# Seven-product (Strassen-style) output projection for the last column group of the last layer, with a three-bank PSUM layout and a residual tail overlapped with the final product

A Trainium2 kernel in Tile, reviewed for correctness before it was run.

## The reference

~~~python
import jax, jax.numpy as jnp
from jax import lax
import numpy as np
D_MODEL = 2048
BATCH = 1
SEQ = 512
DEPTH = 2
D_MIX = D_MODEL
CONV_W = D_MIX // 4
CONV_K = 3
SB_HEADS = 8
SB_HD = 128
SB_W = SB_HEADS * SB_HD
SB_BLOCK = 128
GLA_HEADS = 4
GLA_W = D_MIX - CONV_W - SB_W
GLA_DV = GLA_W // GLA_HEADS
GLA_DK = GLA_DV // 2
GLA_LR = 16
GLA_TAU = 16.0
GLA_CHUNK = 64
EPS = 1e-6
IN_SPLITS = (CONV_W,) * 4 + (SB_W,) * 4 + (GLA_HEADS * GLA_DK,) * 2 + (GLA_W,) * 2 + (GLA_LR,)
N_IN = sum(IN_SPLITS)
kernel_name = "hybrid_conv_stickbreak_gla_parallel"
def _rmsnorm(x, g):
    xf = x.astype(jnp.float32)
    y = xf * lax.rsqrt(jnp.mean(xf * xf, axis=-1, keepdims=True) + EPS)
    return y * g.astype(jnp.float32)
def _short_conv(h, b_gate, c_gate, w, bias):
    u = c_gate * h
    y = lax.conv_general_dilated(
        u, w[:, None, :], window_strides=(1,), padding=[(CONV_K - 1, 0)],
        dimension_numbers=("NWC", "WIO", "NWC"), feature_group_count=CONV_W)
    return b_gate.astype(jnp.float32) * (y + bias).astype(jnp.float32)
def _stick_breaking(q, k, v):
    b, s, nh, hd = q.shape
    qh = q.transpose(0, 2, 1, 3) * (hd ** -0.5)
    kh = k.transpose(0, 2, 1, 3)
    vh = v.transpose(0, 2, 1, 3)
    kpos = jnp.arange(s)
    def block(i):
        start = i * SB_BLOCK
        qb = lax.dynamic_slice_in_dim(qh, start, SB_BLOCK, axis=2)
        z = jnp.einsum("bhqd,bhkd->bhqk", qb, kh)
        qpos = start + jnp.arange(SB_BLOCK)
        mask = kpos[None, :] < qpos[:, None]
        log_keep = jnp.where(mask, jax.nn.log_sigmoid(-z), 0.0)
        later = lax.cumsum(log_keep, axis=3, reverse=True) - log_keep
        w = jnp.where(mask, jnp.exp(jax.nn.log_sigmoid(z) + later), 0.0)
        return jnp.einsum("bhqk,bhkd->bhqd", w, vh)
    out = lax.map(block, jnp.arange(s // SB_BLOCK))
    return out.transpose(1, 0, 3, 2, 4).reshape(b, s, nh * hd)
def _gla(q, k, v, g):
    b, s, nh, dk = q.shape
    dv = v.shape[-1]
    nc = s // GLA_CHUNK
    q = q * (dk ** -0.5)
    def to_chunks(t):
        return t.reshape(b, nc, GLA_CHUNK, nh, t.shape[-1]).transpose(1, 0, 3, 2, 4)
    causal = jnp.tril(jnp.ones((GLA_CHUNK, GLA_CHUNK), dtype=bool))[:, :, None]
    def step(state, inp):
        qc, kc, vc, gc = inp
        cum = jnp.cumsum(gc, axis=2)
        o_inter = jnp.einsum("bhck,bhkv->bhcv", qc * jnp.exp(cum), state)
        diff = cum[:, :, :, None, :] - cum[:, :, None, :, :]
        decay = jnp.where(causal, jnp.exp(jnp.minimum(diff, 0.0)), 0.0)
        att = jnp.einsum("bhtk,bhsk,bhtsk->bhts", qc, kc, decay)
        o_intra = jnp.einsum("bhts,bhsv->bhtv", att, vc)
        last = cum[:, :, -1:, :]
        k_dec = kc * jnp.exp(last - cum)
        new_state = state * jnp.exp(last[:, :, 0, :, None]) + jnp.einsum("bhsk,bhsv->bhkv", k_dec, vc)
        return new_state, o_inter + o_intra
    init = jnp.zeros((b, nh, dk, dv), jnp.float32)
    _, o = lax.scan(step, init, (to_chunks(q), to_chunks(k), to_chunks(v), to_chunks(g)))
    return o.transpose(1, 0, 3, 2, 4).reshape(b, s, nh, dv)
def _layer(x, norm_g, w_in, conv_w, conv_b, sb_qn_g, sb_kn_g, gla_w_up, gla_b_up, gla_on_g, w_out):
    b, s, _ = x.shape
    h = _rmsnorm(x, norm_g).astype(x.dtype)
    proj = h @ w_in
    split_points = np.cumsum(IN_SPLITS)[:-1].tolist()
    (cv_h, cv_b, cv_c, cv_g,
     sb_q, sb_k, sb_v, sb_g,
     gl_q, gl_k, gl_v, gl_g, gl_lr) = jnp.split(proj, split_points, axis=-1)
    f32 = jnp.float32
    y_conv = _short_conv(cv_h, cv_b, cv_c, conv_w, conv_b) * jax.nn.silu(cv_g.astype(f32))
    q = _rmsnorm(sb_q.reshape(b, s, SB_HEADS, SB_HD), sb_qn_g)
    k = _rmsnorm(sb_k.reshape(b, s, SB_HEADS, SB_HD), sb_kn_g)
    v = sb_v.reshape(b, s, SB_HEADS, SB_HD).astype(f32)
    y_sb = _stick_breaking(q, k, v) * jax.nn.silu(sb_g.astype(f32))
    g = jax.nn.log_sigmoid((gl_lr @ gla_w_up + gla_b_up).astype(f32)) / GLA_TAU
    o = _gla(gl_q.reshape(b, s, GLA_HEADS, GLA_DK).astype(f32),
             gl_k.reshape(b, s, GLA_HEADS, GLA_DK).astype(f32),
             gl_v.reshape(b, s, GLA_HEADS, GLA_DV).astype(f32),
             g.reshape(b, s, GLA_HEADS, GLA_DK))
    y_gla = _rmsnorm(o, gla_on_g).reshape(b, s, GLA_W) * jax.nn.silu(gl_g.astype(f32))
    mix = jnp.concatenate([y_conv, y_sb, y_gla], axis=-1).astype(x.dtype)
    return x + mix @ w_out
def setup_inputs(seed: int = 0) -> dict:
    key = jax.random.key(seed)
    ks = jax.random.split(key, 12)
    f32 = jnp.float32
    n = lambda k, shape: jax.random.normal(k, shape, f32)
    x = n(ks[0], (BATCH, SEQ, D_MODEL))
    norm_g = 1.0 + 0.02 * n(ks[1], (DEPTH, D_MODEL))
    w_in = n(ks[2], (DEPTH, D_MODEL, N_IN)) * D_MODEL ** -0.5
    conv_w = n(ks[3], (DEPTH, CONV_K, CONV_W)) * CONV_K ** -0.5
    conv_b = 0.02 * n(ks[4], (DEPTH, CONV_W))
    sb_qn_g = 1.0 + 0.02 * n(ks[5], (DEPTH, SB_HD))
    sb_kn_g = 1.0 + 0.02 * n(ks[6], (DEPTH, SB_HD))
    gla_w_up = n(ks[7], (DEPTH, GLA_LR, GLA_HEADS * GLA_DK)) * GLA_LR ** -0.5
    gla_b_up = 0.02 * n(ks[8], (DEPTH, GLA_HEADS * GLA_DK))
    gla_on_g = 1.0 + 0.02 * n(ks[9], (DEPTH, GLA_DV))
    w_out = n(ks[10], (DEPTH, D_MIX, D_MODEL)) * (D_MIX ** -0.5) * 0.5
    return {"x": x, "norm_g": norm_g, "w_in": w_in, "conv_w": conv_w, "conv_b": conv_b,
            "sb_qn_g": sb_qn_g, "sb_kn_g": sb_kn_g, "gla_w_up": gla_w_up, "gla_b_up": gla_b_up,
            "gla_on_g": gla_on_g, "w_out": w_out}
def reference(x, norm_g, w_in, conv_w, conv_b, sb_qn_g, sb_kn_g, gla_w_up, gla_b_up, gla_on_g, w_out):
    h = x
    for l in range(DEPTH):
        h = _layer(h, norm_g[l], w_in[l], conv_w[l], conv_b[l], sb_qn_g[l], sb_kn_g[l],
                   gla_w_up[l], gla_b_up[l], gla_on_g[l], w_out[l])
    return h
_drawn_inputs = setup_inputs
def setup_inputs(seed=0):
    import zlib
    import numpy as np
    out = dict(_drawn_inputs(seed))
    spreads = {}
    factors = {'norm_g': 4.135,
     'conv_b': 26.472,
     'sb_qn_g': 35.278,
     'sb_kn_g': 35.661,
     'gla_b_up': 63.602,
     'gla_on_g': 64.0}
    for name, (base, spread) in spreads.items():
        noise = np.random.default_rng([zlib.crc32(name.encode()), seed]).standard_normal(out[name].shape)
        drawn = base * np.exp(spread * noise) if base else spread * noise
        out[name] = __import__('jax').numpy.asarray(drawn.astype(out[name].dtype))
    for name, factor in factors.items():
        out[name] = (out[name] * factor).astype(out[name].dtype)
    return out
~~~

## The kernel before

This version passed the check below.

Parts that the change does not touch are left out, as marked.

~~~python
import concourse.bass as bass
import concourse.tile as tile
from concourse import bass_isa, mybir
from concourse._compat import with_exitstack
F32 = mybir.dt.float32
F16 = mybir.dt.float16
BF16 = mybir.dt.bfloat16
I32 = mybir.dt.int32
U8 = mybir.dt.uint8
AF = mybir.ActivationFunctionType
ALU = mybir.AluOpType
AX = mybir.AxisListType
LNEXP = "natural_log_exp_and_others"
PSUM = bass.MemoryType.PSUM
DRAM = bass.MemoryType.DRAM
P = 128
EPS = 1e-6
TAU = 16.0
XBITS = 7.0
RED = bass_isa.ReduceOp
CV_H, CV_B, CV_C, CV_G = 0, 512, 1024, 1536
SB_Q, SB_K, SB_V, SB_G = 2048, 3072, 4096, 5120
GL_Q, GL_K, GL_V, GL_G, GL_LR = 6144, 6400, 6656, 7168, 7680
QUICK = ((3, 4, 5, 6), (3, 4, 5, 6))
QUICK_IN = ("conv c 1", "gla gate 1", "conv g 1", "conv g 0", "conv c 0") + tuple(f"{n} {j}" for n in "gqk" for j in range(4))
AHEAD = (8, 17, 21)
TWICE = ("wm", "wgm", "wq", "ws", "wp", "vu", "bm", "bsmix", "gsmix", "lr", "xr0", "xrm", "xrt", "xtot", "xrstd", "xrs", "qz")
CHUNKS = ((((3, 0), (2, 512)), (3, 2)), (((1, 0), (0, 256)), (1, 0)))
@with_exitstack
def hybrid_trunk(ctx, tc, x, norm_g, w_in, conv_w, conv_b, sb_qn_g, sb_kn_g,
                 gla_w_up, gla_b_up, gla_on_g, w_out, out):
    nc = tc.nc
    V, S, G, T = nc.vector, nc.scalar, nc.gpsimd, nc.tensor
    depth, D = norm_g.shape
    seq = x.shape[1]
    KT = D // P
    NT = seq // P
    HK = KT // 2
    GW = 256
    LR = 16
    GX = GW + LR
    NG = D // GW
    const = ctx.enter_context(tc.tile_pool(name="const", bufs=1))
    stage = ctx.enter_context(tc.tile_pool(name="stage", bufs=2))
    wpool = ctx.enter_context(tc.tile_pool(name="wpool", bufs=3))
    big = ctx.enter_context(tc.tile_pool(name="big", bufs=2))
    work = ctx.enter_context(tc.tile_pool(name="work", bufs=2))
    small = ctx.enter_context(tc.tile_pool(name="small", bufs=2))
    psp = ctx.enter_context(tc.tile_pool(name="psp", bufs=3, space=PSUM))
    psz = ctx.enter_context(tc.tile_pool(name="psz", bufs=2, space=PSUM))
    psm = ctx.enter_context(tc.tile_pool(name="psm", bufs=1, space=PSUM))
    dram = ctx.enter_context(tc.tile_pool(name="dram", bufs=1, space=DRAM))
    uid = [0]
    def nm(s):
        uid[0] += 1
        return f"{s}_{uid[0]}"
    def sm(n, tag, bufs=None):
        return small.tile([P, n], F32, tag=tag, name=nm(tag), bufs=bufs or 1 + (tag in TWICE))
    def wk(shape, tag, bufs=None, dt=F32):
        return work.tile(shape, dt, tag=tag, name=nm(tag), bufs=bufs)
    def newbig(tag, shape, dt, side):
        return big.tile(shape, dt, tag=f"big{side}", name=nm(tag))
    def bank(pool, tag):
        return pool.tile([P, 512], F32, tag=tag, name=nm("ps" + tag))
    def bank2():
        return psz.tile([P, 2, 512], F32, tag="z", name=nm("psz"))
    S.preload_act_table_set(LNEXP)
    xin = x.rearrange("b s d -> (b s) d")
    xs = dram.tile([seq, D], F32, tag="xs", name="xs")
    xt = [newbig("x", [P, 2, D], F32, 1) for _ in range(2)]
    def xload(t):
        nc.sync.dma_start(xt[t // 2][:, t % 2, :], xin[t * P:(t + 1) * P, :])
    grow = wk([4, D // 4], "e")
    nc.sync.dma_start(grow, norm_g[0].rearrange("(r c) -> r c", r=4))
    ngr = const.tile([P, depth, KT], F32, tag="ngr", name="ngr")
    S.dma_start(ngr, norm_g.rearrange("l (p k) -> p l k", k=KT))
# ... lines 77 to 79 left out
    ones = const.tile([P, 1], F32, tag="ones", name="ones")
    V.memset(ones, 1.0)
    epst = const.tile([P, 1], F32, tag="epst", name="epst")
# ... lines 83 to 91 left out
    ident = const.tile([P, P], F32, tag="ident", name="ident")
    V.tensor_scalar(ident, colno, pno, None, ALU.is_equal)
    HT = P // 2
    LEV = [64, 32, 16, 8, 4, 2, 1, 0]
    masks = const.tile([P, len(LEV) - 1, NT, P // 2], U8, tag="masks", name="masks")
    mdiag = const.tile([P, P], U8, tag="mdiag", name="mdiag")
# ... lines 98 to 110 left out
    avg = const.tile([P, 1], F32, tag="avg", name="avg")
    G.memset(avg, 1.0 / P)
    HT = P // 2
# ... lines 114 to 118 left out
    NP = depth * (12 + 4 + 1 + 1 + 2 + 1)
# ... lines 120 to 134 left out
    par = const.tile([P, NP], F32, tag="par", name="par")
    def pcol(k, i):
        return par[:, base[k] + i:base[k] + i + 1]
    def allmax(src, n, tag):
        gm = sm(n, tag + "gm")
        G.partition_all_reduce(gm, src, P, RED.absmax)
        return gm
    def pow2(dst, m, lift, tag):
# ... lines 143 to 147 left out
    def order(a, b):
        tc.add_manual_dep(a.ins, b.ins.name, mybir.DependencyInfo(
            mybir.DependencyClass.NoSync, mybir.DependencyReason.DATA), reason="order")
    def rsqrt(dst, src, scale, n, tag):
        r0 = sm(n, tag + "r0")
        ln = S.activation(r0, src, AF.Ln, scale=scale, bias=epst)
        if tables:
            order(ln, tables[-1])
        S.activation(r0, r0, AF.Exp, scale=-0.5)
        m = sm(n, tag + "rm")
        V.tensor_scalar(m, src, scale, EPS, ALU.mult, ALU.add)
        t = sm(n, tag + "rt")
        V.scalar_tensor_tensor(t, r0, -0.5, r0, ALU.mult, ALU.mult)
        V.tensor_tensor(t, t, m, ALU.mult)
        V.scalar_tensor_tensor(dst, t, 1.5, r0, ALU.add, ALU.mult)
    def rsqrt_bits(m, tag):
        n = m.shape[-1]
        r = sm(n, tag + "r0")
        V.tensor_scalar(r.bitcast(I32), m.bitcast(I32), -0.5, float(0x5F375A86), ALU.mult, ALU.add)
        t = sm(n, tag + "rt")
        for i in range(3):
            V.tensor_tensor(t, r, r, ALU.mult)
# ... lines 170 to 172 left out
    identb = const.tile([P, P], BF16, tag="identb", name="identb")
# ... lines 174 to 190 left out
    xun = const.tile([P, depth], F32, tag="xun", name="xun")
    kg = const.tile([P, depth, P], F32, tag="kg", name="kg")
    zun = const.tile([P, depth], F32, tag="zun", name="zun")
    nzun = const.tile([P, depth], F32, tag="nzun", name="nzun")
    nbu = const.tile([P, depth, 2], F32, tag="nbu", name="nbu")
    onmax = const.tile([P, depth], F32, tag="onmax", name="onmax")
    gmx = sm(depth, "gu")
    gain_bits(0)
    V.tensor_reduce(gmx, ngr, AX.X, ALU.max, apply_absolute_value=True)
    gps = bank(psm, "m")
    T.transpose(gps[:depth, :P], gmx, ident)
    gtop = sm(depth + 1, "gtop")
# ... lines 203 to 210 left out
    xsc = const.tile([P, depth], F32, tag="xsc", name="xsc")
# ... lines 212 to 214 left out
    for lift in range(2):
        inoff.append(const.tile([P, depth], F32, tag=f"inoff{lift}", name=f"inoff{lift}"))
# ... lines 217 to 219 left out
    cmask = const.tile([P, P], BF16, tag="cmask", name="cmask")
    V.tensor_scalar(cmask, colno, pno, -1e30, ALU.is_ge, ALU.mult)
    heads = const.tile([P, 2], F16, tag="heads", name="heads")
    for h in range(2):
        V.tensor_scalar(heads[:, h:h + 1], pno, 63.5, None, ALU.is_gt if h else ALU.is_lt)
    def layer_consts():
        pps = bank(psm, "m")
        T.transpose(pps[:, :NP], prow, ident[:NP, :NP])
        V.tensor_copy(par, pps[:, :NP])
# ... lines 229 to 245 left out
    names = []
    def spec(name, l, src, cols):
        if name in (QUICK[l] if src is w_out else QUICK_IN):
            quick.add(len(specs))
        specs.append((l, src, cols))
        names.append(str(name))
    for l in range(depth):
        for name, cols in (("gla v 0", [(GL_V, GW)]), ("gla v 1", [(GL_V + GW, GW), (GL_LR, LR)]),
                           ("gla q", [(GL_Q, GW)]), ("gla k", [(GL_K, GW)]),
                           ("gla gate 0", [(GL_G, GW)]), ("gla gate 1", [(GL_G + GW, GW)])):
            spec(name, l, w_in, cols)
        def conv(j):
            for n, c0 in (("h", CV_H), ("c", CV_C), ("g", CV_G), ("b", CV_B)):
# ... lines 259 to 263 left out
        conv(1)
        for gi in range(NG):
            spec(gi, l, w_out, [(gi * GW, GW)])
    mixun = {}
    loaded = {}
# ... lines 269 to 272 left out
    def fetch(i, behind=None):
        l, src, cols = specs[i]
        queue = nc.gpsimd if i > 2 else nc.sync
        staged[i] = st = []
        whole[i] = stage.tile([P, KT, GW], F32, tag="st", name=nm("st"))
        for h in range(2):
            s_ = whole[i][:, h * HK:(h + 1) * HK, :]
            c0 = cols[0][0]
            load = queue.dma_start(s_, src[l, h * HK * P:(h + 1) * HK * P, c0:c0 + GW].rearrange(
                "(k p) n -> p k n", p=P), max_dma_last_dim=1024)
            if behind is not None:
                order(load, behind)
            st.append(s_)
        if len(cols) > 1:
            c0, w = cols[1]
            narrow[i] = wk([P, KT, w], "kT")
            nc.sync.dma_start(narrow[i], src[l, :, c0:c0 + w].rearrange("(k p) n -> p k n", p=P))
    def early(i):
        return i in quick and specs[i][1] is not w_out
    def wmax(i, h):
        if h == 0:
# ... lines 294 to 343 left out
    def whi0(h, q, eng):
        if q == 0:
            wh = wpool.tile([P, HK, GX], F16, tag="wh", name=nm("wh"))
            wl = wpool.tile([P, HK, GX], F16, tag="wl", name=nm("wl"))
# ... lines 348 to 355 left out
    def whi(i, h):
        wh = wpool.tile([P, HK, GX], F16, tag="wh", name=nm("wh"))
        wl = wpool.tile([P, HK, GX], F16, tag="wl", name=nm("wl"))
# ... lines 359 to 368 left out
    def squares(i, mm):
        with tc.high_priority():
            for h in range(2):
                a = wmax(i, h)
                if not h:
                    order(a, mm)
                if ksq:
# ... lines 376 to 389 left out
    def wsums(i):
# ... lines 391 to 393 left out
        for _ in range(3):
            a = [wpool.tile([P, HK, GX], F16, tag=t, name=nm(t)).rearrange("p k c -> p (k c)") for t in ("wh", "wl")]
# ... lines 396 to 399 left out
        def split(b, n):
# ... lines 401 to 403 left out
            return hi
        if specs[i][1] is w_out:
            split(b11, 0)
            V.tensor_tensor(b11, b11, b12, ALU.add)
# ... lines 408 to 427 left out
    def weights():
        i = cursor[0]
        cursor[0] += 1
        held = names[i][:2] == "v " or names[i] == "conv h 1"
        if i + 2 < len(specs) and not held:
            with tc.high_priority():
                fetch(i + 2)
        assert not hooks
        def first(mm):
            squares(i + 1, mm)
            if held:
                with tc.high_priority():
                    fetch(i + 2, added[0])
        if i and i + 1 < len(specs):
            hooks.extend([first, lambda mm: parts_of(i + 1, mm)])
        return loaded.pop(i)
# ... lines 444 to 447 left out
    for dst, ap in rows:
        nc.sync.dma_start(dst, ap)
    ssq = sm(NT * 3, "ssq").rearrange("p (t g) -> p t g", g=3)
    xscale = {}
# ... lines 452 to 473 left out
    def xlow(t, h, dst, on_pe):
        ps = xps.pop((t, h))
        xh, xl = (a[:, t, h * HK:(h + 1) * HK, :] for a in dst)
        if not on_pe:
            V.tensor_tensor(xl, ps, xh, ALU.subtract)
            return
        for i in range(0, HK, 4):
            T.matmul(ps[:, i:i + 4, :], negi, xh[:, i:i + 4, :], start=False, stop=True, skip_group_check=True)
        S.activation(xl, ps, AF.Copy)
    def xprep(l, t, dst):
        xnorm(l, t)
        for h in range(2):
            xgain(t, h)
            if t:
                xhigh(t, h, dst)
                xlow(t, h, dst, False)
                continue
            xv = xt[t // 2][:, t % 2, h * (D // 2):(h + 1) * (D // 2)]
# ... lines 492 to 494 left out
            for i in range(2):
                nc.sync.dma_start_transpose(dst[i][:, t, h * HK:(h + 1) * HK, :], parts[:, i])
    def halves(tag, side):
        return [newbig(tag, [P, NT, KT, P], F16, side) for _ in range(2)]
    mix = halves("x", 0)
    mixd = [dram.tile([P, 2 * NT, KT, P], F16, tag=f"mixd{l}", name=f"mixd{l}") for l in range(depth)]
# ... lines 501 to 528 left out
    xsquare(2)
    xlow(1, 0, mix, False)
    xlow(1, 1, mix, False)
    xnorm(0, 2)
    xgain(2, 0)
# ... lines 534 to 540 left out
    xgain(3, 1)
    xlow(2, 0, mix, False)
    xlow(2, 1, mix, False)
    wmax(1, 1)
    wscale(1)
    xhigh(3, 0, mix)
    xhigh(3, 1, mix)
    whi(1, 0)
    xlow(3, 0, mix, False)
    xlow(3, 1, mix, False)
    wlo(1, 0)
    whi(1, 1)
    wlo(1, 1)
    byhand.__exit__(None, None, None)
    for l in range(depth):
        last = l == depth - 1
        xh, xl = mix
        def project_cols():
            w, u = weights()
            ps = [bank(psp, "p") for _ in range(2)]
            for h in range(2):
                wh, wl = w[h]
                for c, o in enumerate(ps):
                    cs = slice(c * P, (c + 1) * P)
                    for kk in range(HK):
                        k = h * HK + kk
                        st_ = (h == 0 and kk == 0)
                        en = (h == 1 and kk == HK - 1)
                        T.matmul(o, wh[:, kk, cs], xh[:, :, k, :], start=st_, stop=False)
                        T.matmul(o, wh[:, kk, cs], xl[:, :, k, :], start=False, stop=False)
                        mm = T.matmul(o, wl[:, kk, cs], xh[:, :, k, :], start=False, stop=en)
                        if not h and not c and kk in (0, HK - 1):
                            hook(mm)
            lastmm[0] = mm
            return ps, u
        def tok_mm(o, ah, al, w, t, k, n, st_, en):
            wh, wl = w[k // HK]
            kk = k % HK
            T.matmul(o, ah[:, t, k, :], wh[:, kk, :n], start=st_, stop=False, skip_group_check=True)
            T.matmul(o, ah[:, t, k, :], wl[:, kk, :n], start=False, stop=False, skip_group_check=True)
            return T.matmul(o, al[:, t, k, :], wh[:, kk, :n], start=False, stop=en, skip_group_check=True)
        def project_toks(ah, al, late=()):
            w, u = weights()
            ps = [bank(psp, "p") for _ in range(2)]
            rounds = [[k for k in range(h * HK, (h + 1) * HK) if k not in late] for h in range(2)] + [list(late)]
            lastk = [q for q in rounds if q][-1][-1]
            for ks in rounds:
                for t in range(NT):
                    o = ps[t // 2][:, (t % 2) * GW:(t % 2 + 1) * GW]
                    for k in ks:
                        mm = tok_mm(o, ah, al, w, t, k, GW, k == 0 and t % 2 == 0, k == lastk)
                        if not t and k == 0 or t == 1 and k == rounds[0][-1]:
                            hook(mm)
            return ps, u
        def sums_of(src, parts, room):
            def do(f, *a):
                steps.append(f(*a))
            for t in range(2):
                (h11, h12), (h21, h22), (l11, l12), (l21, l22) = (
                    (a[:, q, 0::2, :], a[:, q, 1::2, :]) for a in src for q in (t, t + 2))
                def put(n, a):
                    hi, lo = (p_[:, t] for p_ in parts[n])
                    S.activation(hi, a, AF.Copy)
                    do(V.tensor_tensor, lo, a, hi, ALU.subtract)
                e, g, f = room(t)
                do(V.tensor_tensor, f, h22, l22, ALU.add)
                do(V.tensor_tensor, e, h21, f, ALU.subtract)
                do(V.tensor_tensor, e, e, l21, ALU.add)
                do(V.tensor_tensor, g, h11, e, ALU.subtract)
                do(V.tensor_tensor, g, g, l11, ALU.add)
                put(0, g)
                do(V.tensor_tensor, f, g, f, ALU.subtract)
                put(3, f)
                put(1, e)
                do(V.tensor_tensor, e, h12, g, ALU.subtract)
                do(V.tensor_tensor, e, e, l12, ALU.add)
                put(2, e)
            return parts
        def msums():
            parts = [[wk([P, 2, HK, P], tag, bufs, F16) for _ in range(2)] for tag, bufs in
                     (("zw", None), ("v", None), ("th", 2))]
            parts.append([wk([P, 2, HK, P], tag, 1, F16) for tag in ("raw", "qp")])
            if last:
                free = [a[:, n] for a in [newbig("x", [P, 4, HK, P], F32, 1) for _ in range(2)] for n in range(3)]
                return sums_of(mix, parts, lambda t: free[3 * t:3 * t + 3])
            return sums_of(mix, parts, lambda t: [wk([P, HK, P], tag) for tag in ("g", "g", "kT")])
        def xsums():
            parts = []
            for _ in range(2):
                a = newbig("s", [P, 4, 2, HK, P], F16, 1 - l)
                parts.extend([a[:, 2 * n], a[:, 2 * n + 1]] for n in range(2))
            return sums_of((xh, xl), parts, lambda t: [wk([P, HK, P], tag) for tag in ("zw", "zw", "g")])
        def project_quick(src, sums, y, cols):
            (w11, wT2, w22, wT3, w21, wt1, wT4), u = weights()
            (pa, pb), (pd, pf) = ([bk[:, n * GW:(n + 1) * GW] for n in range(2)]
                                  for bk in [bank(psp, "p") for _ in range(2)])
            a11, a12, a22 = ([a[:, 2 * r:2 * r + 2, c::2, :] for a in src] for r, c in ((0, 0), (0, 1), (1, 1)))
            s_, a21_22, a12_s, a11_21 = sums
            def prod(o, w, a, start, stop=False):
                for t in range(1 if cols else 2):
                    for kk in range(HK):
                        for i, (p_, q_) in enumerate(((0, 0), (0, 1), (1, 0))):
                            st_ = start and t == kk == i == 0
                            en = stop and kk == HK - 1 and i == 2
                            if cols:
                                mm = T.matmul(o, w[q_][:, kk, :], a[p_][:, :, kk, :], start=st_, stop=en,
                                              skip_group_check=True)
                            else:
                                mm = T.matmul(o[:, t * P:(t + 1) * P], a[p_][:, t, kk, :], w[q_][:, kk, :], start=st_,
                                              stop=en, skip_group_check=True)
                            if start and t == kk == 0 and i == 2 and o is pa:
                                hook(mm)
                return mm
            y11, y12, y21, y22 = (
                y[:, c, r * GW:(r + 1) * GW] if cols else y[:, 2 * r:2 * r + 2, c * P:(c + 1) * P]
                for r in range(2) for c in range(2))
            za, zb, zd, zf = (a if cols else a.rearrange("p (t c) -> p t c", c=P) for a in (pa, pb, pd, pf))
            prod(pa, w11, a11, True)
            hook(prod(pb, wT2, s_, False))
            S.activation(y12, za, AF.Copy)
            V.tensor_tensor(y21, zb, y12, ALU.subtract)
            prod(pf, w22, a12_s, True)
            prod(pd, wT3, a11_21, False)
            S.activation(y22, zd, AF.Copy)
            prod(pa, w21, a12, False)
            prod(pb, wt1, a21_22, False, True)
            S.activation(y11, za, AF.Copy)
            V.tensor_tensor(y12, zb, y12, ALU.subtract)
            V.tensor_tensor(y22, y12, y22, ALU.subtract)
            lastmm[0] = prod(pd, wT4, a22, False, True)
            V.tensor_tensor(y12, zf, y12, ALU.add)
            yield 0, u
            V.tensor_tensor(y21, zd, y21, ALU.subtract)
            yield 2, u
        def project(cols, dst):
            if cursor[0] not in quick:
                return project_cols() if cols else project_toks(xh, xl)
            y = dst()
            for _, u in project_quick((xh, xl), insums, y, cols):
                pass
            if cols:
                return [y[:, c, :] for c in range(2)], u
            return [y[:, 2 * b:2 * b + 2, :].rearrange("p a c -> p (a c)") for b in range(2)], u
        def project_by_token(ah, al, n):
            w, u = weights()
            ps = []
            for t in range(NT):
                o = bank(psp, "p")
                for i, (a_, part) in enumerate(((ah, 0), (al, 0), (ah, 1))):
                    for k in range(KT):
                        mm = T.matmul(o[:, :n], a_[:, t, k, :], w[k // HK][part][:, k % HK, :n],
                                      start=i == 0 and k == 0, stop=i == 2 and k == KT - 1)
                        if not t and (not i and not k or i == 2 and k == KT - 1):
                            hook(mm)
                ps.append(o)
                yield t, o, u
        def project_gate(mx=None, logistic=False, room=None):
            g = []
            def dst():
                g.append(room or wk([P, 2, seq], "g"))
                return g[0]
            ps, u = project(True, dst)
            quick_ = bool(g)
            g = dst() if not quick_ else g[0]
            top = sm(2, "gtop2") if mx is not None else None
            for c in range(2):
                y = g[:, c, :]
                if logistic:
                    a = wk([P, seq], "ga") if quick_ else y
                    tables.append(S.activation(a, ps[c], AF.Sigmoid, scale=u))
                    for b in tables[-9:-1]:
                        order(tables[-1], b)
                    if mx is None:
                        V.scalar_tensor_tensor(y, ps[c], u, a, ALU.mult, ALU.mult)
                    else:
# ... lines 716 to 723 left out
                tables.append(S.activation(a, a, AF.Exp))
                if mx is None:
                    V.tensor_tensor(y, y, a, ALU.mult)
                else:
                    V.tensor_tensor_reduce(y, y, a, 1.0, 0.28, ALU.mult, ALU.max, top[:, c:c + 1])
            if mx is not None:
                V.tensor_tensor(mx, top[:, :1], top[:, 1:], ALU.max)
            return g, u
# ... lines 732 to 740 left out
        def mixsplit(k, y, s_, dead):
# ... lines 742 to 750 left out
            V.scalar_tensor_tensor(lo, y3, s_, hi, ALU.mult, ALU.subtract)
            if not mix:
                nc.gpsimd.dma_start(mixd[l][:, :, k, :], hl.rearrange("p i t c -> p (i t) c"))
        def mixload():
            mix.extend(halves("m", 1 - l))
            for ks in (slice(0, 2), slice(4, 10), slice(12, KT)):
                assert all(k in split for k in range(ks.start, ks.stop))
                for i in range(2):
                    order(nc.sync.dma_start(mix[i][:, :, ks, :], mixd[l][:, i * NT:(i + 1) * NT, ks, :]), lastmm[0])
        gv = [wk([P, 2, NT, GW], "v", dt=F16) for _ in range(2)]
        gu = sm(2, "gu")
# ... lines 762 to 770 left out
        wup = wk([LR, 2 * P], "ga")
        nc.sync.dma_start(wup, gla_w_up[l])
        w3 = wk([LR, 3, 2 * P], "za", dt=BF16)
        wst = wk([P, 2 * P], "kT", dt=BF16)
# ... lines 775 to 778 left out
        for b in range(0, 8, 3):
            for i in range(min(3, 8 - b)):
                nc.sync.dma_start(wst[(b + i) * LR:(b + i + 1) * LR, :], w3[:, i, :])
        tp = bank(psm, "m")
        lr3 = wk([P, NT, 8, LR], "qT", dt=BF16)
        for t, o, u in project_by_token(xh, xl, GX):
# ... lines 785 to 798 left out
        for p in range(2):
            gp = bank(psm, "m")
            T.matmul(gp, wst[:, p * P:(p + 1) * P], lrT, start=True, stop=True)
            bcol = par[:, base["bu"] + 2 * l + p:base["bu"] + 2 * l + p + 1]
# ... lines 803 to 872 left out
        for p in range(2):
# ... lines 874 to 921 left out
            for two, bias in ((0, (nT[:, p, 0:1], None, nT[:, p, 2:3], None)),
# ... lines 923 to 925 left out
                for t in range(NT):
# ... lines 927 to 929 left out
                    S.activation(et, Pp[:, tsl[t]], AF.Exp, scale=(-1.0 if tgt else 1.0) / TAU,
                                 bias=bias[t] if bias[t] is not None else 0.0)
                    V.scalar_tensor_tensor(et, et, 1.0, (q_ if tgt else k_)[:, tsl[t]], ALU.min, ALU.mult)
                split_src(e[:, 0, :], lambda a: a[:, :256], two)
# ... lines 934 to 949 left out
            for hh in range(2):
# ... lines 951 to 956 left out
                for i, (cs, t, a) in enumerate(seqmm):
                    for n, (vi, ai) in enumerate(((0, 0), (0, 1), (1, 0))):
                        T.matmul(ops_[:, cs], gv[p][:, vi, t, hh * P:(hh + 1) * P], a[ai], start=i == n == 0,
                                 stop=i == len(seqmm) - 1 and n == 2, skip_group_check=True)
            def norm(hh, p=p, ops2=ops2):
                ops_ = ops2[:, hh, :]
                sq = wk([P, seq], "e")
                S.activation(sq, ops_, AF.Square, scale=gu[:, p:p + 1])
                ms = bank(psm, "m")
                T.matmul(ms, avg.to_broadcast([P, P]), sq, start=True, stop=True)
                r_ = wk([P, seq], "e")
# ... lines 968 to 977 left out
            norms.extend([lambda f=norm: f(0), lambda f=norm: f(1)])
            while not p and norms:
                norms.pop(0)()
        def weight_ratio():
# ... lines 982 to 1019 left out
        def conv_out(j, y, room, then=lambda: None):
# ... lines 1021 to 1032 left out
            for c in range(2):
                V.scalar_tensor_tensor(y[:, c, :], ps[c], u, y[:, c, :], ALU.mult, ALU.mult)
            if not j:
                s_ = mixscale(j, limit(bound[:, 0:1]), "c")
            for c in range(2):
# ... lines 1038 to 1043 left out
        def attend(j, qT, kT, qz, vh, vl, vu, g, s_):
            th = [None, None]
            def scores(hh):
                th[hh] = wk([P, 2, 10, P], "th", 2, F16)
                for n, (qtiles, _) in enumerate(CHUNKS):
                    zw = sum((t + 1) * P for t, _ in qtiles)
                    z = bank2().rearrange("p a c -> p (a c)")
                    for t, o in qtiles:
                        for i, (a_, b_) in enumerate(((0, 0), (0, 1), (1, 0))):
                            T.matmul(z[:, o:o + (t + 1) * P], qT[:, a_, t, hh, :], kT[:, b_, :t + 1, hh, :],
                                     start=i == 0 and o % 512 == 0, stop=i == 2, skip_group_check=True)
                    d0, d1 = sorted(o // P + t for t, o in qtiles)
                    zd = z.rearrange("p (b c) -> p b c", c=P)[:, d0:d1 + 1:d1 - d0, :]
                    V.tensor_tensor(zd, zd, cmask.rearrange("p (o c) -> p o c", o=1).to_broadcast([P, 2, P]), ALU.add)
                    a = wk([P, 896], "za")
                    parts = a.bitcast(F16)
# ... lines 1060 to 1074 left out
                    for i, part in enumerate((wh, wl)):
                        nc.sync.dma_start_transpose(th[hh][:, i, 7 * n:7 * n + zw // P, :], part)
            def values(hh):
                hs = slice(hh * P, (hh + 1) * P)
                op = bank(psm, "m").rearrange("p (t c) -> p t c", c=P)
                y = wk([P, NT, P], "e")
                for n, (qtiles, cols) in enumerate(CHUNKS):
                    at = {t: 7 * n + o // P for t, o in qtiles}
                    top, q0 = max(at), min(at)
                    for kt in range(top + 1):
                        ts_ = [t for t in cols if t >= kt]
                        first = at[ts_[0]] + kt
                        step = at[cols[1]] - at[cols[0]]
                        c0 = 2 * n + cols.index(ts_[0])
                        for i, (a_, b_) in enumerate(((vh, 0), (vh, 1), (vl, 0))):
                            T.matmul(op[:, c0:c0 + len(ts_), :], a_[:, kt, hs],
                                     th[hh][:, b_, first:first + (len(ts_) - 1) * step + 1:step, :],
                                     start=n == i == kt == 0, stop=n == 1 and i == 2 and kt == top,
                                     skip_group_check=True)
                V.scalar_tensor_tensor(y, op[:, ::-1, :], vu[:, 1:2], g[:, hh, :].rearrange("p (t c) -> p t c", c=P),
# ... lines 1095 to 1097 left out
        for j in range(4):
            bm = sm(2, "bm")
            ps, u = project(False, lambda: wk([P, NT, GW], "kT"))
            vhl = wk([P, 2, NT, GW], "v", dt=F16)
            vh, vl = vhl[:, 0], vhl[:, 1]
# ... lines 1103 to 1118 left out
            for n in range(2):
                raw = []
                def dst():
                    raw.append(wk([P, NT, GW], *(("kT",) if n else ("raw", 1))))
                    return raw[0]
                ps, u = project(False, dst)
                copied = bool(raw)
                if not copied:
                    raw.append(wk([P, NT, GW], "raw", 1))
                raw = raw[0]
                for b in range(2):
                    rb = raw[:, 2 * b:2 * b + 2, :]
                    if not copied:
                        S.activation(rb, ps[b].rearrange("p (a c) -> p a c", a=2), AF.Copy)
                    e = wk([P, 2 * GW], "e")
# ... lines 1134 to 1141 left out
                r8 = raw.rearrange("p a (h c) -> p (a h) c", c=P)
                if not n:
                    qu = sm(1, "qu")
                    V.tensor_scalar(qu, u, nzun[:, l:l + 1], 2.0 ** 25, ALU.mult, ALU.mult)
# ... lines 1146 to 1158 left out
                                       ALU.mult, ALU.subtract)
                nT_ = wk([P, 2, NT, 2, P], "kT" if n else "qT", dt=F16)
                for i in range(2):
                    nc.sync.dma_start_transpose(nT_[:, i].rearrange("p t h c -> p (t h) c"), parts[:, i])
                qkT.append(nT_)
                go()
            attend(j, *qkT, qz, vh, vl, vu, g, s_)
        conv_out(1, *conv_in(1, go), go)
        while later:
            go()
        if not last:
            back = S.preload_act_table_set(LNEXP)
            order(back, tables[-1])
            tables.append(back)
        if not last:
            xt = [newbig("x", [P, 2, D], F32, l) for _ in range(2)]
            ssq = sm(NT * 3, "ssq").rearrange("p (t g) -> p t g", g=3)
        res_src = xin if l == 0 else xs
        steps, out_ = [], {}
        mh, ml = mix
        def finish(gi, t, n, ps, u, rt, ot):
            cs = slice(gi * GW, (gi + 1) * GW)
            dst = ot[:, t:t + n, :] if last else xt[t // 2][:, t % 2:t % 2 + n, cs]
            out_.setdefault(gi, []).append(
                V.scalar_tensor_tensor(dst, ps.rearrange("p (a c) -> p a c", c=GW)[:, :n, :], u, rt[:, t:t + n, :],
                                       ALU.mult, ALU.add))
            to = out[0] if last else xs
            nc.sync.dma_start(to[t * P:(t + n) * P, cs].rearrange("(t p) c -> p t c", p=P), dst)
            if not last and gi >= 5:
                a = gi if gi > 5 else 0
                for i in range(t, t + n):
                    S.activation(junk((gi + 1 - a) * GW), xt[i // 2][:, i % 2, a * GW:(gi + 1) * GW], AF.Square,
                                 accum_out=ssq[:, i, gi - 5:gi - 4])
        for gi in range(NG):
            rt = wk([P, NT, GW], "qT")
            S.dma_start(rt, res_src[:, gi * GW:(gi + 1) * GW].rearrange("(t p) c -> p t c", p=P))
            ot = wk([P, NT, GW], "kT") if last else None
            if gi == 1:
                sums = msums()
                for a in steps[AHEAD[0]:]:
                    order(a, out_[0][1])
            if gi == 2:
                for n in range(2):
                    for a in steps[AHEAD[1 + n]:]:
                        order(a, out_[1][n])
            if gi in QUICK[l]:
                y = wk([P, NT, GW], "g")
                for t, u in project_quick(mix, sums, y, False):
                    finish(gi, t, 2, y[:, t:t + 2, :].rearrange("p a c -> p (a c)"), u, rt, ot)
                if gi == max(QUICK[l]) and not last:
                    gb = gains(l + 1)
            elif gi == NG - 1:
                for t, o, u in project_by_token(mh, ml, GW):
                    finish(gi, t, 1, o[:, :GW], u, rt, ot)
                    if not last:
                        with tc.high_priority():
                            xprep(l + 1, t, mix)
            else:
                ps, u = project_toks(mh, ml, (11, 2, 3) if not gi else ())
                for b in range(2):
                    finish(gi, 2 * b, 2, ps[b], u, rt, ot)
_INS = ["x", "norm_g", "w_in", "conv_w", "conv_b", "sb_qn_g", "sb_kn_g",
        "gla_w_up", "gla_b_up", "gla_on_g", "w_out"]
_OUTS = [((1, 512, 2048), "float32")]
def kernel(**inputs):
    import numpy as _np
    import concourse.bacc as _bacc
    import concourse.tile as _tile
    from concourse import mybir as _mybir
    from concourse.bass_utils import run_bass_kernel_spmd as _run
    nc = _bacc.Bacc("TRN2", target_bir_lowering=False, num_devices=1)
    arrays, args = {}, []
    for name in _INS:
        a = _np.ascontiguousarray(inputs[name])
        arrays[f"in_{name}_dram"] = a
        args.append(nc.dram_tensor(f"in_{name}_dram", a.shape, _mybir.dt.from_np(a.dtype), kind="ExternalInput").ap())
    for i, (shape, dtype) in enumerate(_OUTS):
        dt = _mybir.dt.from_np(_np.dtype(dtype))
        args.append(nc.dram_tensor(f"out_{i}_dram", shape, dt, kind="ExternalOutput").ap())
    with _tile.TileContext(nc, schedule_with_timeline_sim=True) as tc:
        hybrid_trunk(tc, *args)
    r = _run(nc, [arrays], core_ids=[0])
    got = tuple(r.results[0][f"out_{i}_dram"] for i in range(len(_OUTS)))
    return got[0]
~~~

## The change

The last `w_out` group of layer 1 moves from the plain per-token projection to the seven-product scheme that groups 3 to 6 already use, so the kernel ends with less matmul work. To shorten the tail, the four accumulators are spread over three PSUM banks, so the `pf` result can be read without sharing a bank with the last product in `pd`. An `end` callback writes the upper half of the tokens and pre-combines the residual with the finished terms before the last product. Only one fused multiply-subtract per token tile and its store then remain after the last matmul.

~~~diff
--- before.py
+++ after.py
@@ -20,9 +20,9 @@
 RED = bass_isa.ReduceOp
 CV_H, CV_B, CV_C, CV_G = 0, 512, 1024, 1536
 SB_Q, SB_K, SB_V, SB_G = 2048, 3072, 4096, 5120
 GL_Q, GL_K, GL_V, GL_G, GL_LR = 6144, 6400, 6656, 7168, 7680
-QUICK = ((3, 4, 5, 6), (3, 4, 5, 6))
+QUICK = ((3, 4, 5, 6), (3, 4, 5, 6, 7))
 QUICK_IN = ("conv c 1", "gla gate 1", "conv g 1", "conv g 0", "conv c 0") + tuple(f"{n} {j}" for n in "gqk" for j in range(4))
 AHEAD = (8, 17, 21)
 TWICE = ("wm", "wgm", "wq", "ws", "wp", "vu", "bm", "bsmix", "gsmix", "lr", "xr0", "xrm", "xrt", "xtot", "xrstd", "xrs", "qz")
 CHUNKS = ((((3, 0), (2, 512)), (3, 2)), (((1, 0), (0, 256)), (1, 0)))
@@ -629,12 +629,13 @@
             for _ in range(2):
                 a = newbig("s", [P, 4, 2, HK, P], F16, 1 - l)
                 parts.extend([a[:, 2 * n], a[:, 2 * n + 1]] for n in range(2))
             return sums_of((xh, xl), parts, lambda t: [wk([P, HK, P], tag) for tag in ("zw", "zw", "g")])
-        def project_quick(src, sums, y, cols):
+        def project_quick(src, sums, y, cols, end=None):
             (w11, wT2, w22, wT3, w21, wt1, wT4), u = weights()
-            (pa, pb), (pd, pf) = ([bk[:, n * GW:(n + 1) * GW] for n in range(2)]
-                                  for bk in [bank(psp, "p") for _ in range(2)])
+            banks = [bank(psp, "p") for _ in range(3 if end else 2)]
+            pa, pb, pd, pf = ([bk[:, n * GW:(n + 1) * GW] for bk in banks for n in range(2)] if not end else
+                              [banks[i][:, n * GW:(n + 1) * GW] for i, n in ((0, 0), (0, 1), (1, 0), (2, 0))])
             a11, a12, a22 = ([a[:, 2 * r:2 * r + 2, c::2, :] for a in src] for r, c in ((0, 0), (0, 1), (1, 1)))
             s_, a21_22, a12_s, a11_21 = sums
             def prod(o, w, a, start, stop=False):
                 for t in range(1 if cols else 2):
@@ -666,8 +667,14 @@
             prod(pb, wt1, a21_22, False, True)
             S.activation(y11, za, AF.Copy)
             V.tensor_tensor(y12, zb, y12, ALU.subtract)
             V.tensor_tensor(y22, y12, y22, ALU.subtract)
+            if end:
+                V.tensor_tensor(y12, zf, y12, ALU.add)
+                end(u, None)
+                prod(pd, wT4, a22, False, True)
+                end(u, zd)
+                return
             lastmm[0] = prod(pd, wT4, a22, False, True)
             V.tensor_tensor(y12, zf, y12, ALU.add)
             yield 0, u
             V.tensor_tensor(y21, zd, y21, ALU.subtract)
@@ -1200,9 +1207,22 @@
             if gi == 2:
                 for n in range(2):
                     for a in steps[AHEAD[1 + n]:]:
                         order(a, out_[1][n])
-            if gi in QUICK[l]:
+            if gi in QUICK[l] and gi == NG - 1:
+                y = wk([P, NT, GW], "g")
+                def end(u, z):
+                    if z is None:
+                        finish(gi, 0, 2, y[:, :2, :].rearrange("p a c -> p (a c)"), u, rt, ot)
+                        V.scalar_tensor_tensor(ot[:, 2:, P:], y[:, 2:, P:], u, rt[:, 2:, P:], ALU.mult, ALU.add)
+                        V.scalar_tensor_tensor(rt[:, 2:, :P], y[:, 2:, :P], u, rt[:, 2:, :P], ALU.mult, ALU.subtract)
+                        return
+                    for t in range(2):
+                        V.scalar_tensor_tensor(ot[:, 2 + t, :P], z[:, t, :], u, rt[:, 2 + t, :P], ALU.mult, ALU.subtract)
+                        nc.sync.dma_start(out[0][(2 + t) * P:(3 + t) * P, gi * GW:], ot[:, 2 + t, :])
+                for _ in project_quick(mix, sums, y, False, end):
+                    pass
+            elif gi in QUICK[l]:
                 y = wk([P, NT, GW], "g")
                 for t, u in project_quick(mix, sums, y, False):
                     finish(gi, t, 2, y[:, t:t + 2, :].rearrange("p a c -> p (a c)"), u, rt, ot)
                 if gi == max(QUICK[l]) and not last:
~~~

## The check

The check is the build for the chip, then a run in the instruction-level simulator with its race detector on. The run must end, and the outputs must be finite and agree with the reference within bounds. The ways it can end:

A. it passes
B. a data race: two accesses to the same memory (SBUF, PSUM or DRAM) that nothing orders, a PSUM bank conflict among them
C. a semaphore race: a wait that different increments can meet, or an increment or clear that is not ordered with a wait and can change what the wait sees
D. deadlock or hang: instructions wait on each other for ever, whether the build finds the cycle, the simulator stops, or the run times out
E. NaN or inf turns up in an output or on the way
F. wrong values: finite, but they differ from the reference by more than the check allows
G. a read of memory that was never written or still holds another tile's data, or an access out of bounds
H. the build refuses the kernel: no space, an operand or instruction that the hardware rules do not allow, or a check of the builder such as low-precision accumulation
I. the chip stops the program with an error

## The review, before the run

**PSUM start flags against the new bank layout (least trusted place).**
- In the old layout `pa, pb` are the halves of one bank and `pd, pf` the halves of the other. Only two products carry a start: `prod(pa, w11, a11, True)` and `prod(pf, w22, a12_s, True)`.
- `prod(pb, wT2, s_, False)` and `prod(pd, wT3, a11_21, False)` have no start. They are right only because the start of the bank's other half has cleared the written-bits of the whole bank, so their first matmul overwrites. The Trainium skill's PSUM page says that a start clears the 2 KiB bank it writes, and only that one.
- With `end`, the pairs `((0, 0), (0, 1), (1, 0), (2, 0))` put `pd` in `banks[1]` and `pf` in `banks[2]`. `pb` still shares `banks[0]` with `pa`, which is sound.
- `pf`'s start now clears `banks[2]`. Nothing starts `banks[1]`: the calls on `pd` are `prod(pd, wT3, a11_21, False)` and `prod(pd, wT4, a22, False, True)`, and `st_ = start and ...` is false in both.
- The three `psp` slots have been reused all through both layers. Earlier users shown (`project_cols`, `project_toks`, `project_by_token`, `project_quick`) all write columns 0 to 255 on 128 partitions, so those bits are set. The first `pd` matmul therefore adds to an earlier group's finite sums.
- `skip_group_check=True` silences the group check. Tile orders the slot's reuse but clears nothing.

**Effect on the output.** Call the leftover R.
- `S.activation(y22, zd, AF.Copy)` copies the product plus R, so the final `y22` is off by −R.
- `wT4` is added to the same bank, so `z` in `end(u, zd)` is off by +R.
- Rows 256 to 511 of columns 1792 to 2047 are wrong in both column halves. That is 256×256 of 512×2048 values, one sixteenth of the output.
- R is a full accumulator from another product, of the same order as the real one, so the error after `u` is as large as the projection itself.
- R is finite, so NaN is unlikely. The simulator might instead treat the accumulation as a read of another tile's bytes. However, the matmul names the bank as its output, and by the time `S.activation` reads it the new tile has written it. Wrong values are the likelier first sign.

**Checked and found safe.**
- Slots: three `"p"` tiles against `bufs=3`. They wait for group 6's banks, which later reads free, and nothing circular is visible.
- Algebra of the tail: `rt` becomes `y21*u - rt`, then `z*u - rt` gives `(z - y21)*u + x`. This matches the old `y21 = zd - y21` followed by `finish`.
- `y12` gets `zf` added before `finish(gi, 0, 2, ...)`. `y22` is formed from `y12` before that addition, as it was before the change.
- The in-place update of `rt[:, 2:, :P]` follows `finish`, which reads only `rt[:, 0:2, :]`. The write to `ot[:, 2:, P:]` reads the other columns.
- Shapes: `z[:, t, :]` is 128×128 and `ot[:, 2 + t, :]` is 128×256. `out[0][..., gi * GW:]` is 128×256 for `gi = 7`. Each store reads `ot` after both halves are written, in tracked dependencies.
- Control: the generator returns without a yield, so `for _ in ...: pass` runs it once. `lastmm` is left unset, but nothing later uses it.
- Weights: `QUICK[1]` containing 7 marks the last spec quick, so the seven weight parts are built as for groups 4 to 6. No hooks remain for the last spec.
- `sums` and `mix` live long enough. The tags of `y`, `rt` and `ot` are those already used by groups 3 to 6.
- Layer 0 is unchanged: 7 is not in `QUICK[0]`, so `project_by_token` still runs there.
- Bank conflicts: Tile serialises two engines' accesses to a bank within one tile, and the extra bank only removes sharing.

Chances: A 5%, B 2%, C 1%, D 2%, E 4%, F 66%, G 16%, H 3%, I 1%.

Forecast: F

## The result

The version read memory that it had not written, or went out of bounds.

~~~text
RuntimeError: Attempt to read data for psum tensor psp_2103_24220 (id: 287) accessed memory that's potentially conflicting with
  - psp_2083_23826 (line 64, id: 285)
~~~

## The repair

A later version passed the same check. Against the failing version:

~~~diff
--- before.py
+++ after.py
@@ -655,19 +655,19 @@
             y11, y12, y21, y22 = (
                 y[:, c, r * GW:(r + 1) * GW] if cols else y[:, 2 * r:2 * r + 2, c * P:(c + 1) * P]
                 for r in range(2) for c in range(2))
             za, zb, zd, zf = (a if cols else a.rearrange("p (t c) -> p t c", c=P) for a in (pa, pb, pd, pf))
             prod(pa, w11, a11, True)
             hook(prod(pb, wT2, s_, False))
             S.activation(y12, za, AF.Copy)
             V.tensor_tensor(y21, zb, y12, ALU.subtract)
             prod(pf, w22, a12_s, True)
-            prod(pd, wT3, a11_21, False)
+            prod(pd, wT3, a11_21, end is not None)
             S.activation(y22, zd, AF.Copy)
             prod(pa, w21, a12, False)
             prod(pb, wt1, a21_22, False, True)
             S.activation(y11, za, AF.Copy)
             V.tensor_tensor(y12, zb, y12, ALU.subtract)
             V.tensor_tensor(y22, y12, y22, ALU.subtract)
             if end:
                 V.tensor_tensor(y12, zf, y12, ALU.add)
                 end(u, None)
~~~

## Why

**The fault.** `project_quick` accumulates into four half-banks, and in the old layout two of them never carried a start of their own. `prod(pb, wT2, s_, False)` relied on the start of `pa`, and `prod(pd, wT3, a11_21, False)` relied on the start of `pf`. Each pair shared one 2 KiB bank.

That reliance is sound while the pair shares the bank and the starting product comes first. The Trainium skill's PSUM page says a starting matmul clears the written-bits of the whole bank its output lies in, on the 32-partition quadrants it writes (all four here), and of no other bank. The sharing half's first matmul then finds its bits clear and overwrites.

The change breaks the second pair when `end` is given. `((0, 0), (0, 1), (1, 0), (2, 0))` gives `pa` and `pb` the halves of `banks[0]`, `pd` the first half of `banks[1]`, and `pf` the first half of `banks[2]`. Now `prod(pf, w22, a12_s, True)` clears `banks[2]`, and nothing clears `banks[1]`. Both products into `pd` pass `start` as False, so `st_ = start and t == kk == i == 0` is false for every matmul there.

**How the message arises.**
- `banks[1]` takes one of the three `psp` slots, all used many times before.
- Every earlier user shown of tag "p" writes at least columns 0 to 255 on all 128 partitions, so the written-bits of `pd`'s columns are set.
- The first matmul of `prod(pd, wT3, a11_21, False)` therefore adds to what the slot holds. Adding means reading, and nothing has yet been written through the new tile.
- The simulator sees tensor `psp_2103_24220` read bytes that still belong to `psp_2083_23826`, and stops.

The `psp_` prefix comes from `nm("ps" + tag)` with tag "p". Counting back from the marker for lines 77 to 79, line 64 is the `return pool.tile(...)` of `bank`. Both names are therefore such banks.

**The repair.** The only changed line is `prod(pd, wT3, a11_21, end is not None)`; nothing else is in the diff.
- With `end` given, the first matmul into `banks[1]` carries a start, overwrites its output and clears the bits of the whole bank.
- The `t` = 1 half, written later without a start, finds its bits clear and overwrites as well.
- `prod(pd, wT4, a22, False, True)` then accumulates on the `wT3` product's sums, as intended.
- Without `end`, the flag stays False and the shared-bank layout is unchanged. The hook in `prod` fires only for `pa`, so the new start adds no hook.

This cures the fault. The stale sum no longer enters the result, and the later version passed the whole check, the comparison with the reference included.

**What is not settled.** The message does not name the instruction. That the tensor is `banks[1]` and the reader is the first `pd` matmul follows from the code and from the one-line repair. Which earlier product owned `psp_2083_23826` is not shown. The run stopped before any comparison, so the size of the wrong values was not observed.

## On a chip

Yes, by the code and the Trainium skill's PSUM page: a matmul without a start adds wherever the written-bit is set, and the chip raises no error. Rows 256 to 511 of output columns 1792 to 2047 would be silently wrong by a leftover accumulator; this was not run on a chip.

## The review in hindsight

The review found the cause exactly: `pd` lost its shared start when it moved to `banks[1]`, and its first matmul adds to an earlier group's sums. It chose F, with 16% on G, so the letter was wrong.

The step that went wrong is: "However, the matmul names the bank as its output, and by the time `S.activation` reads it the new tile has written it." The sentence before it had named the accumulation as a possible read; this one dismissed that and took the evacuation to be the first read. An accumulating matmul is itself a reader of its output, and this one reads before the tile has written anything.

The review had already said as much: "The first `pd` matmul therefore adds to an earlier group's finite sums." Since `bank(psp, "p")` makes a new tile in a reused slot, those sums belong to another tile. That read comes before any value can reach the output comparison, so the review's own sentence led to G. Its account of the −R and +R errors describes what would follow if nothing stopped the read.

## What to carry to other kernels

When a change moves an accumulator to another PSUM bank, list for each bank, and each 32-partition quadrant of it, the first matmul that writes there and check that this one carries a start. A start clears the written-bits of its own bank only, on the quadrants it writes, so a half-bank that borrowed its neighbour's start loses it when the pair is split. A matmul without a start on set bits reads its output, so in a reused slot where the new tile has written nothing yet it reads the earlier tile's bytes. Here the simulator reported that as a stale read before any output was compared.
